# A change to a kernel

A Trainium2 kernel in raw Bass. Each change is traced through the code before it is run; then its result is given, and at the end why.

## The inputs

From the reference program:

~~~python
D_MODEL = 1024
BATCH = 1
SEQ = 512
DEPTH = 2
N_MIXERS = 2
EPS = 1e-6
M_HEADS = 8
M_QK_DIM = D_MODEL // (2 * M_HEADS)
M_V_DIM = D_MODEL // M_HEADS
M_CHUNK = 64
GATE_CAP = 15.0
M_IN = 2 * M_HEADS * M_QK_DIM + M_HEADS * M_V_DIM + D_MODEL + 2 * M_HEADS
A_HEAD_DIM = 64
A_Q_HEADS = D_MODEL // A_HEAD_DIM
A_KV_HEADS = 2
A_GROUP = A_Q_HEADS // A_KV_HEADS
WINDOW = 128
A_BLOCK = 128
A_IN = (A_Q_HEADS + 2 * A_KV_HEADS) * A_HEAD_DIM
D_FF = int(math.ceil(8 * D_MODEL / 3 / 128)) * 128
CONV_W = 3
N_MLSTM_LAYERS = (DEPTH + 1) // 2
N_ATTN_LAYERS = DEPTH // 2
kernel_name = "hybrid_mlstm_swa_sink_convffn"
_drawn_inputs = setup_inputs
def setup_inputs(seed: int = 0) -> dict:
    key = jax.random.key(seed)
    ks = jax.random.split(key, 24)
    nrm = lambda k, shape, s: jax.random.normal(k, shape, jnp.float32) * s
    LM, LA = N_MLSTM_LAYERS, N_ATTN_LAYERS
    f_bias = jnp.broadcast_to(jnp.linspace(3.0, 6.0, M_HEADS), (LM, M_HEADS)) + nrm(ks[2], (LM, M_HEADS), 0.1)
    i_bias = nrm(ks[3], (LM, M_HEADS), 0.1)
    gain = lambda k: 1.0 + nrm(k, (DEPTH, D_MODEL), 0.02)
    return {
        "x": nrm(ks[0], (BATCH, SEQ, D_MODEL), 1.0),
        "m_w_in": nrm(ks[1], (LM, D_MODEL, M_IN), D_MODEL ** -0.5),
        "m_gate_bias": jnp.stack([i_bias, f_bias], axis=1),
        "m_head_norm": 1.0 + nrm(ks[4], (LM, M_HEADS * M_V_DIM), 0.02),
        "m_w_out": nrm(ks[5], (LM, M_HEADS * M_V_DIM, D_MODEL), (M_HEADS * M_V_DIM) ** -0.5),
        "a_w_in": nrm(ks[6], (LA, D_MODEL, A_IN), D_MODEL ** -0.5),
        "a_b_in": nrm(ks[7], (LA, A_IN), 0.02),
        "a_sinks": nrm(ks[8], (LA, A_Q_HEADS), 0.5),
        "a_w_out": nrm(ks[9], (LA, A_Q_HEADS * A_HEAD_DIM, D_MODEL), (A_Q_HEADS * A_HEAD_DIM) ** -0.5),
        "a_b_out": nrm(ks[10], (LA, D_MODEL), 0.02),
        "norm_mix_pre": gain(ks[11]),
        "norm_mix_post": gain(ks[12]),
        "norm_ffn_pre": gain(ks[13]),
        "norm_ffn_post": gain(ks[14]),
        "f_w_up": nrm(ks[15], (DEPTH, D_MODEL, 2 * D_FF), D_MODEL ** -0.5),
        "f_conv_w": nrm(ks[16], (DEPTH, CONV_W, D_FF), CONV_W ** -0.5),
        "f_conv_b": nrm(ks[17], (DEPTH, D_FF), 0.02),
        "f_w_down": nrm(ks[18], (DEPTH, D_FF, D_MODEL), D_FF ** -0.5),
    }
def setup_inputs(seed=0):
    import zlib
    import numpy as np
    out = dict(_drawn_inputs(seed))
    spreads = {}
    factors = {'m_head_norm': 2.68, 'a_sinks': 7.666, 'norm_ffn_post': 3.2, 'f_conv_b': 3.316}
    for name, (base, spread) in spreads.items():
        noise = np.random.default_rng([zlib.crc32(name.encode()), seed]).standard_normal(out[name].shape)
        drawn = base * np.exp(spread * noise) if base else spread * noise
        out[name] = __import__('jax').numpy.asarray(drawn.astype(out[name].dtype))
    for name, factor in factors.items():
        out[name] = (out[name] * factor).astype(out[name].dtype)
    return out
~~~

## The kernel

This version passes the check below. Parts that the changes do not touch are left out, as marked.

~~~python
from contextlib import ExitStack
import concourse.bass as bass
from concourse import mybir
F32 = mybir.dt.float32
F32R = mybir.dt.float32r
BF16 = mybir.dt.bfloat16
ALU = mybir.AluOpType
ACT = mybir.ActivationFunctionType
AX = mybir.AxisListType
P = 128
EPS = 1e-6
GATE_CAP = 15.0
# ... lines 13 to 16 left out
def trunk(nc, x, m_w_in, m_gate_bias, m_head_norm, m_w_out, a_w_in, a_b_in, a_sinks, a_w_out,
          a_b_out, norm_mix_pre, norm_mix_post, norm_ffn_pre, norm_ffn_post, f_w_up, f_conv_w,
          f_conv_b, f_w_down, out):
    S, D = x.shape[1], x.shape[2]
    NB = S // P
    KT = D // P
    FF = f_w_down.shape[1]
    FT = FF // P
    MH = m_gate_bias.shape[2]
    DK, DV = D // (2 * MH), D // MH
    DH = 64
    QH = a_sinks.shape[1]
    KVH = (a_w_in.shape[2] // DH - QH) // 2
# ... lines 30 to 33 left out
    AG = 4
    ASTEPS = QH // AG
    assert NB == 4 and KT == 8 and FT == 22 and MH == 8 and DV == P and DK == 64 and KVH == 2
    QK_UNITS, V_UNITS, O_UNITS = 2 * MH * DK // P, MH * DV * D // (P * D), D // P
    TAIL = 4
    G_GATE = 0
    G_QK = 1
    G_V = G_QK + QK_UNITS
    G_O = G_V + V_UNITS
    G_MOUT = G_O + O_UNITS
    G_UP = [G_MOUT + KT, 0]
# ... lines 45 to 50 stand in the diff
    SLOT = [7] + [n % 4 for n in range(QK_UNITS + V_UNITS + O_UNITS)]
    FFN_SLOTS = [4 + n % 4 for n in range(2 * FT)] + [n % 2 for n in range(FT - TAIL)]
# ... lines 53 to 59 stand in the diff
        return counted(max([q for q in range(g) if SLOT[q] == SLOT[g]], default=-1))
    def counted(g):
        return g + 1 + CREDIT
    with ExitStack() as ctx:
        def sb(name, shape, dt=F32):
            return ctx.enter_context(nc.sbuf_tensor(name, shape, dt))
        def sem(name):
            return ctx.enter_context(nc.semaphore(name))
        ps = ctx.enter_context(nc.psum_tensor("ps", [P, 8, HALF], F32))
# ... lines 69 to 71 left out
        act_hi = sb("act_hi", [P, KT, S], F32R)
        act_lo = sb("act_lo", [P, KT, S], F32R)
# ... lines 74 to 77 left out
        KB = 256
# ... lines 79 to 82 left out
        u_rows = sb("u_rows", [MH, S])
# ... lines 84 to 86 left out
        VECS = 2 * 4 * FT + MH + A_UNITS
# ... lines 88 to 90 left out
        a_bias = vecs[:, 8 * FT + MH:VECS]
# ... lines 92 to 104 left out
        o_sig = arena[:, 16 * KB:32 * KB].rearrange("p (k t) -> p k t", k=KT)
        rows = arena[0:MH, 16 * KB:32 * KB].rearrange("p (r t) -> p r t", r=8)
        qk_t = arena[:, 32 * KB:48 * KB].rearrange("p (k t) -> p k t", k=QK_UNITS)
# ... lines 108 to 113 left out
        gated = arena[:, 32 * KB:36 * KB].rearrange("p (k t) -> p k t", k=KT)
        q_t = arena[:, 0:16 * KB].rearrange("p (k t) -> p k t", k=KT)
        k_t = arena[:, 16 * KB:18 * KB]
        v_t = arena[:, 18 * KB:20 * KB]
        va = arena[:, 20 * KB:22 * KB].rearrange("p (c f) -> p c f", c=NB)
# ... lines 119 to 127 left out
        raw_in = [sem(f"raw_in{i}") for i in range(4)]
        w_hi_done, w_lo_done, w_used = sem("w_hi_done"), sem("w_lo_done"), sem("w_used")
        x_in = [sem(f"x_in{i}") for i in range(NB)]
        gain_in = sem("gain_in")
        vec_in, const_in, bout_in = sem("vec_in"), sem("const_in"), sem("bout_in")
        vec_mm, vec_done = sem("vec_mm"), sem("vec_done")
        out_done = sem("out_done")
        pool_done = sem("pool_done")
        act_chain, dve_chain = sem("act_chain"), sem("dve_chain")
        y_done, rs_post, rs_pre = sem("y_done"), sem("rs_post"), sem("rs_pre")
        yb_done, h_done = sem("yb_done"), sem("h_done")
        zn_done, zt_done, z_hi, z_lo = sem("zn_done"), sem("zt_done"), sem("z_hi"), sem("z_lo")
        cv0, cv1, cv2 = (sem(n) for n in ("cv0", "cv1", "cv2"))
        silu_done, hid_done = sem("silu_done"), sem("hid_done")
        hid_hi, hid_lo = sem("hid_hi"), sem("hid_lo")
        pj_used = sem("pj_used")
        tr_mm, gt_done, dsel_done, dec_mm, kt_mm, kw_done = (
            sem(n) for n in ("tr_mm", "gt_done", "dsel_done", "dec_mm", "kt_mm", "kw_done"))
        v_mm, v_done = sem("v_mm"), sem("v_done")
        row_ready = sem("row_ready")
        row_act = sem("row_act")
        u_mm, e_raw, e_exp, st_mm, w_done, n_mm, num_done, c_done, sq_done = (
            sem(n) for n in ("u_mm", "e_raw", "e_exp", "st_mm", "w_done", "n_mm", "num_done",
                             "c_done", "sq_done"))
        o_tanh, o_done = sem("o_tanh"), sem("o_done")
        fac_dve, fac_act = sem("fac_dve"), sem("fac_act")
        hs_done, ht_mm, gated_done, op_hi, op_lo = (
            sem(n) for n in ("hs_done", "ht_mm", "gated_done", "op_hi", "op_lo"))
# ... lines 156 to 161 stand in the diff
        def products(n):
            last = [G_MOUT + KT, G_DOWN[0] + FT, G_AOUT + KT, G_DOWN[1] + FT][n // NB] - 1
            return (w_used, counted(last)) if n % NB == NB - 1 else (y_done, n - n // NB + 1)
        def block_work(s):
            c, i = s // ASTEPS, s % ASTEPS
            if c < NB:
                return {0: [("out", c - 2, 3), ("y", c - 2), ("turn", "out", c - 1, 0)],
                        1: [("out", c - 1, 0), ("post", c - 2), ("turn", "out", c - 1, 1)],
                        2: [("out", c - 1, 1), ("pre", c - 2), ("turn", "norm", c - 2, 0)],
# ... lines 171 to 175 left out
                    ("pre", NB - 2), ("turn", "norm", NB - 2, 0), ("turn", "norm", NB - 2, 1),
                    ("out", NB - 1, 3), ("y", NB - 1), ("post", NB - 1), ("pre", NB - 1),
                    ("turn", "norm", NB - 1, 0), ("turn", "norm", NB - 1, 1)]
        AT_STEPS = NB * ASTEPS
        WORK = [[w for w in block_work(s) if w[2 if w[0] == "turn" else 1] >= 0]
                for s in range(AT_STEPS + 2)]
        TURNS = [w for ws in WORK for w in ws if w[0] == "turn"]
        def turn_of(what, b, half):
# ... lines 184 to 192 stand in the diff
                    w_lo[:, slot].rearrange("p (k c) -> p k c", k=KT))
        block = ctx.enter_context(nc.Block())
        @block.sync
        def _(sp):
            def load(g, src, dst=None):
                s = SLOT[g] % 4
                dst = raw[:, s] if dst is None else dst
                nc.sync.dma_start(dst, src).then_inc(raw_in[s], 16)
            def load_free(g):
                last = [q for q in range(g) if SLOT[q] % 4 == SLOT[g] % 4]
                if last:
                    sp.wait_ge(w_lo_done, counted(last[-1]))
# ... lines 205 to 209 left out
            for b in range(NB):
# ... lines 211 to 213 left out
                if b == 1:
                    w_k = m_w_in[0].rearrange("(k p) n -> p k n", p=P)
                    wg = raw[:, 3].rearrange("p (k c) -> p k c", k=KT)
# ... lines 217 to 222 left out
            def load_qk(n):
                load_free(G_QK + n)
                load(G_QK + n, w_k[:, :, n * P:(n + 1) * P],
                     raw[:, SLOT[G_QK + n] % 4].rearrange("p (k c) -> p k c", k=KT))
# ... lines 227 to 242 left out
            for j in range(KVH):
                nc.sync.dma_start(
                    vec_rows[MH:MH + KT, 2, j * DH:(j + 1) * DH],
                    a_b_in[0, j * D // 2:(j + 1) * D // 2].rearrange("(t d) -> t d", d=DH))\
                    .then_inc(vec_in, 16)
            nc.sync.dma_start(vec_rows[MH + KT:MH + A_UNITS, 2],
                              a_b_in[0, QH * DH:].rearrange("(c p) -> c p", p=P))\
                .then_inc(vec_in, 16)
            for n in range(4, QK_UNITS):
                load_qk(n)
            VC = 2 * MH * DK
            for n in range(V_UNITS):
                half, kp = n // 4, n % 4
                load_free(G_V + n)
                load(G_V + n, w_k[:, 2 * kp:2 * kp + 2, VC + half * HALF:VC + (half + 1) * HALF],
                     raw[:, SLOT[G_V + n] % 4].rearrange("p (k c) -> p k c", k=2))
            OC = VC + MH * DV
            for n in range(O_UNITS):
                load_free(G_O + n)
                load(G_O + n, w_k[:, :, OC + n * P:OC + (n + 1) * P],
                     raw[:, SLOT[G_O + n] % 4].rearrange("p (k c) -> p k c", k=KT))
            sp.wait_ge(zn_done, NB)
            gains(norm_mix_post[0], norm_ffn_pre[0])
            for k in range(KT):
                load_free(G_MOUT + k)
                load(G_MOUT + k, m_w_out[0, k * P:(k + 1) * P])
            def ffn_loads(l):
                up, down = G_UP[l], G_DOWN[l]
                w_up = f_w_up[l].rearrange("(k p) n -> p k n", p=P)
                for j in range(4):
                    load_free(up + j)
                    tile = FT * (j % 2) + j // 2
                    load(up + j, w_up[:, :, tile * P:(tile + 1) * P],
                         raw[:, j].rearrange("p (k c) -> p k c", k=KT))
                with sp.Fori(1, FT // 2) as i:
                    for j in range(4):
                        sp.wait_ge(w_lo_done, i * 4 + counted(up + j - 4))
                        tile = i * 2 + (FT * (j % 2) + j // 2)
                        nc.sync.dma_start(raw[:, j].rearrange("p (k c) -> p k c", k=KT),
                                          w_up[:, :, bass.ds(tile * P, P)]).then_inc(raw_in[j], 16)
                for j in range(2):
                    load_free(down + j)
                    load(down + j, f_w_down[l, j * P:(j + 1) * P])
                with sp.Fori(1, (FT - TAIL) // 2) as i:
                    for j in range(2):
                        sp.wait_ge(w_lo_done, i * 2 + counted(down + j - 2))
                        nc.sync.dma_start(raw[:, j], f_w_down[l, bass.ds(i * (2 * P) + j * P, P)])\
                            .then_inc(raw_in[j], 16)
                for n in range(FT - TAIL, FT):
                    load_free(down + n)
                    load(down + n, f_w_down[l, n * P:(n + 1) * P])
            ffn_loads(0)
            sp.wait_ge(zn_done, 2 * NB)
            gains(norm_ffn_post[0], norm_mix_pre[1])
            wa = a_w_in[0].rearrange("(k p) n -> p k n", p=P)
# ... lines 298 to 311 stand in the diff
            for k in range(KT):
                load_free(G_AOUT + k)
                load(G_AOUT + k, a_w_out[0, k * P:(k + 1) * P])
            ffn_loads(1)
            sp.wait_ge(zn_done, 4 * NB)
            gains(norm_ffn_post[1], None)
            for b in range(NB):
                sp.wait_ge(h_done, 3 * NB + b + 1)
# ... lines 320 to 322 left out
        def _(pool):
# ... lines 324 to 327 left out
            nc.gpsimd.memset(ones[:], 1.0).then_inc(w_used, CREDIT)
# ... lines 329 to 342 left out
            for n in range(O_UNITS):
                pool.wait_ge(o_tanh, n + 1)
                nc.gpsimd.tensor_scalar(o_sig[:, n], o_sig[:, n], hn_half[:, n:n + 1], hn_half[:, n:n + 1],
                                        ALU.mult, ALU.add).then_inc(o_done, 1)
        @block.scalar
        def _(act):
# ... lines 349 to 353 left out
            def split_hi(g):
                s = SLOT[g]
                act.wait_ge(raw_in[s % 4], landed(g))
                act.wait_ge(w_used, freed(g))
                nc.scalar.copy(w_hi[:, s], raw[:, s % 4]).then_inc(w_hi_done, 1)
            def rsqrt_mean(b, ss):
                dst = stat[:, b % 2, ss + 1:ss + 2]
                link(nc.scalar.activation(dst, stat[:, b % 2, ss:ss + 1], ACT.Ln, scale=1.0 / D,
                                          bias=eps_col[:, 0:1]))
                return nc.scalar.activation(dst, dst, ACT.Exp, scale=-0.5)
# ... lines 364 to 394 left out
            split_hi(G_GATE)
# ... lines 396 to 405 left out
            act.wait_ge(w_used, counted(G_GATE))
# ... lines 407 to 416 left out
            for n in range(4, QK_UNITS):
# ... lines 418 to 450 left out
            for s in range(NS):
# ... lines 452 to 462 left out
                act.wait_ge(w_used, counted(G_O + s))
# ... lines 464 to 471 left out
            for k in range(5, KT):
# ... lines 473 to 496 left out
            def ffn(l):
                up, down = G_UP[l], G_DOWN[l]
                def hi_pair(i, t):
                    for q in range(2):
# ... lines 501 to 503 left out
                        act.wait_ge(w_used, i * 4 + counted(g - 4))
                        nc.scalar.copy(w_hi[:, 4 + s], raw[:, s]).then_inc(w_hi_done, 1)
                def conv(i, t):
                    f = i * 2 + t
                    act.wait_ge(w_used, i * 4 + counted(up + 2 * t))
# ... lines 509 to 528 left out
                with act.Fori(0, (FT - TAIL) // 2 - 1) as i:
                    for j in range(2):
                        act.wait_ge(raw_in[j], i * 16 + landed(down + 2 + j))
                        act.wait_ge(w_used, i * 2 + counted(down + j))
# ... lines 533 to 540 left out
            def ffn_norms(l):
                for b in range(NB):
                    norm_post((2 * l + 1) * NB + b, b, 2 * b)
                    if l == 0:
                        if b == NB - 1:
                            split_hi(G_AIN + 2)
# ... lines 547 to 549 left out
                        if b < 2:
                            split_hi(G_AIN + b)
# ... lines 552 to 555 left out
            for n in range(3, A_UNITS):
                split_hi(G_AIN + n)
            for k in range(2):
                split_hi(G_AOUT + k)
            def probs(s):
                b, blk = s % 2, s // ASTEPS
                lo = P if blk == 0 else 0
                act.wait_ge(mx_done, s + 1)
                for j in range(AG):
                    nc.scalar.activation(sc[:, b, j, lo:], sc[:, b, j, lo:], ACT.Exp,
                                         bias=asm[:, b, 1, j:j + 1], accum_out=asm[:, b, 2, j:j + 1])
                nc.scalar.activation(asm[:, b, 3], asm[:, b, 3], ACT.Exp).then_inc(p_done, 1)
            def turned(s):
                b, blk = s % 2, s // ASTEPS
                act.wait_ge(pt_mm, s + 1)
                lo = P if blk == 0 else 0
                nc.scalar.copy(p_t[:, b, :, lo:], ps[:, 2:4].rearrange("p a (j k) -> p (a j) k", k=2 * P)
                               [:, :, lo:]).then_inc(pt_done, 1)
# ... lines 574 to 588 left out
            for s in range(AT_STEPS + 2):
                if 1 <= s <= AT_STEPS:
                    turned(s - 1)
                if s >= AT_STEPS:
                    for w in sorted(WORK[s], key=lambda w: s == AT_STEPS and w[0] == "y"):
# ... lines 594 to 601 left out
                if s >= 1:
                    for w in WORK[s - 1]:
                        if w[0] in ("y", "post"):
                            work(w)
                if s + 1 < AT_STEPS:
                    probs(s + 1)
                for k in OUT_SPLITS.get(s, []):
                    split_hi(G_AOUT + k)
                for w in WORK[s]:
# ... lines 611 to 616 left out
        def _(dve):
# ... lines 618 to 622 left out
            def split_lo(g):
                s = SLOT[g]
                dve.wait_ge(w_hi_done, g + 1)
                nc.vector.tensor_tensor(w_lo[:, s], raw[:, s % 4], w_hi[:, s].bitcast(F32),
                                        ALU.subtract).then_inc(w_lo_done, 1)
            gains_in = [0]
            def norm_post(n, b, bank, biased=False):
# ... lines 630 to 634 left out
                nc.vector.tensor_tensor(h[:, b], h[:, b], tmp, ALU.add).then_inc(h_done, 1)
            def add_bias(b):
# ... lines 637 to 639 left out
                nc.vector.tensor_tensor(tmp, ps[:, 6:8].rearrange("p a f -> p (a f)"), b_out, ALU.add)\
# ... lines 641 to 658 left out
            nc.vector.memset(C[:], 0.0).then_inc(w_lo_done, CREDIT)
# ... lines 660 to 665 left out
            split_lo(G_GATE)
# ... lines 667 to 669 left out
            split_lo(G_QK)
            norm_lo(2, 2, 4)
            split_lo(G_QK + 1)
            norm_lo(3, 3, 6)
            for n in range(2, 4):
                split_lo(G_QK + n)
# ... lines 676 to 679 left out
            def copy_qk(n):
                dve.wait_ge(w_used, counted(G_QK + n))
                nc.vector.tensor_copy(qk_t[:, n], ps[:, 1 + n % 2]).then_inc(pj_used, 1)
# ... lines 683 to 686 left out
            link(nc.vector.tensor_tensor_scan(rows[:, 3], rows[:, 1], rows[:, 0], 0.0, ALU.add, ALU.max))
            for c in range(NB):
                cs = slice(c * P, (c + 1) * P)
                ins = nc.vector.tensor_tensor_scan(rows[:, 2, cs], rows[:, 1, cs], zrow[:, cs], 0.0,
                                                   ALU.add, ALU.add)
# ... lines 692 to 697 left out
            nc.vector.tensor_tensor(decay[:, 1], u_c[:, :, P - 1], decay[:, 0], ALU.add)\
                .then_inc(row_ready, 1)
            for n in range(1, QK_UNITS):
                if n >= 3:
                    split_lo(G_QK + n + 1)
# ... lines 703 to 711 left out
            split_lo(G_V + 1)
# ... lines 713 to 719 left out
            for n in range(2, V_UNITS):
                split_lo(G_V + n)
# ... lines 722 to 739 left out
            for b in range(NB):
                dve.wait_ge(*values(1, b))
                if b == 1:
                    split_lo(G_O)
                nc.vector.tensor_copy(v_tok[:, b, HALF:], ps[:, 4 + b]).then_inc(v_done, 1)
            def weights(s):
                c, g = s // 2, s % 2
                dve.wait_ge(u_mm, s + 1)
                for t in range(HG):
                    hd = 2 * t + g
                    ins = nc.vector.scalar_tensor_tensor(
                        ew[:, s % 2, t], ps[:, 0, t * P:(t + 1) * P], gt[:, c, 0, hd:hd + 1], causal[:],
                        ALU.add, ALU.min)
# ... lines 753 to 759 left out
            def state(s):
# ... lines 761 to 772 left out
                nc.vector.tensor_tensor(C[pr, :, 0:DV], C[pr, :, 0:DV], new, ALU.add)
                nc.vector.tensor_tensor(C[pr, :, DV], C[pr, :, DV], ps[pr, 5, 8:8 + HG], ALU.add)\
                    .then_inc(c_done, 1)
            def outputs(s):
# ... lines 777 to 783 left out
                else:
# ... lines 785 to 788 left out
                    link(nc.vector.tensor_tensor(dtmp[:, 0], ps[:, 5, 0:HG], dtmp[:, 1], ALU.add))
# ... lines 790 to 794 left out
                else:
                    ins = nc.vector.tensor_tensor(num, intra, itmp[:], ALU.add)
                ins.then_inc(num_done, 1)
                dve.wait_ge(num_done, s + 1)
            def head_factors(n, c0, c1):
                cols = slice(c0 * MH, c1 * MH)
                dve.wait_ge(sq_done, 2 * c1)
                link(nc.vector.reciprocal(fac[:, 0, cols], dm[:, c0:c1].rearrange("p c h -> p (c h)")))
                link(nc.vector.tensor_tensor(fac[:, 2, cols], fac[:, 0, cols], fac[:, 0, cols], ALU.mult))
                nc.vector.tensor_tensor(fac[:, 1, cols], fac[:, 2, cols],
                                        s2[:, c0:c1].rearrange("p c h -> p (c h)"),
# ... lines 806 to 812 left out
            def gate_heads(c, half):
                dve.wait_ge(ht_mm, c + 1)
                dve.wait_ge(o_done, 4 * half + 4)
                ks = slice(4 * half, 4 * half + 4)
                if c >= 1:
                    dve.wait_ge(op_lo, 2 * c - 1 + half)
                nc.vector.tensor_tensor(gated[:, ks], ps[:, 2 * (c % 2) + half]
                                        .rearrange("p (k t) -> p k t", t=P),
                                        o_sig[:, ks, c * P:(c + 1) * P], ALU.mult).then_inc(gated_done, 1)
# ... lines 822 to 827 left out
            for s in range(NS):
                if s >= 1:
                    outputs(s - 1)
                    state(s - 1)
                weights(s)
                weigh(s)
                if s + 1 < NS:
                    split_lo(G_O + s + 1)
            head_factors(1, 0, NB - 1)
            scale_heads(0)
# ... lines 838 to 845 stand in the diff
            gate_heads(0, 1)
            split_lo(G_MOUT + 4)
            gated_lo(0, 1)
            for k in range(5, KT):
                split_lo(G_MOUT + k)
            head_factors(2, NB - 1, NB)
            for c in range(NB):
                if c >= 2:
# ... lines 854 to 856 left out
                else:
                    norm_post(c - 1, c - 1, 4 + 2 * ((c - 1) % 2))
                    if c == NB - 1:
                        split_lo(G_UP[0])
                if c + 1 < NB:
                    gate_heads(c + 1, 0)
                    gate_heads(c + 1, 1)
# ... lines 864 to 870 left out
            for n in range(1, 4):
                split_lo(G_UP[0] + n)
# ... lines 873 to 876 left out
            def ffn(l):
                up, down = G_UP[l], G_DOWN[l]
                def lo_pair(i, t):
                    for q in range(2):
                        s = (2 * t + q) % 4
                        dve.wait_ge(w_hi_done, i * 4 + (up + 2 * t + q + 1))
                        nc.vector.tensor_tensor(w_lo[:, 4 + s], raw[:, s], w_hi[:, 4 + s].bitcast(F32),
                                                ALU.subtract).then_inc(w_lo_done, 1)
                def conv(i, t):
# ... lines 886 to 888 left out
                    nc.vector.scalar_tensor_tensor(cv[:, t, 1:], ps[:, 2 * t, 0:S - 1],
                                                   taps[l][:, 1, bass.ds(f, 1)], cv[:, t, 1:],
                                                   ALU.mult, ALU.add).then_inc(cv1, 1)
                    dve.wait_ge(cv1, i * 2 + n)
                    nc.vector.scalar_tensor_tensor(cv[:, t, 2:], ps[:, 2 * t, 0:S - 2],
                                                   taps[l][:, 0, bass.ds(f, 1)], cv[:, t, 2:],
                                                   ALU.mult, ALU.add).then_inc(cv2, 1)
                    dve.wait_ge(silu_done, i * 2 + n)
                    dve.wait_ge(w_used, i * 4 + counted(up + 2 * t + 1))
# ... lines 898 to 904 left out
                def lo_hid(n):
                    dve.wait_ge(hid_hi, l * FT + n + 1)
                    j = n - (FT - TAIL)
                    hi, lo = (act_hi[:, j], act_lo[:, j]) if j >= 0 else hid_pair[n]
                    nc.vector.tensor_tensor(lo, hid[:, n], hi.bitcast(F32),
                                            ALU.subtract).then_inc(hid_lo, 1)
                for j in range(2):
                    split_lo(down + j)
# ... lines 913 to 916 left out
                with dve.Fori(0, (FT - TAIL) // 2 - 1) as i:
                    for j in range(2):
                        dve.wait_ge(w_hi_done, i * 2 + (down + 2 + j + 1))
                        nc.vector.tensor_tensor(w_lo[:, j], raw[:, j], w_hi[:, j].bitcast(F32),
                                                ALU.subtract).then_inc(w_lo_done, 1)
# ... lines 922 to 926 left out
                for n in range(FT - TAIL, FT):
                    split_lo(down + n)
                    lo_hid(n)
            def ffn_norms(l):
                gains(2 if l == 0 else 1)
                for b in range(NB):
                    norm_post((2 * l + 1) * NB + b, b, 2 * b)
                    if l == 0:
                        if b == NB - 1:
                            split_lo(G_AIN + 2)
                        if b >= 1:
                            norm_lo(2 * NB + b - 1, b - 1, 2 * (b - 1))
                        norm_pre(2 * NB + b, b)
                        if b < 2:
                            split_lo(G_AIN + b)
                if l == 0:
# ... lines 943 to 958 stand in the diff
                lo = P if blk == 0 else 0
                dve.wait_ge(s_mm, s + 1)
                if s >= 2:
                    dve.wait_ge(pt_mm, s - 1)
                for j in range(AG):
                    ins = nc.vector.tensor_tensor_reduce(
                        out=sc[:, b, j, lo:], in0=ps[:, j // 2, (j % 2) * 2 * P + lo:(j % 2 + 1) * 2 * P],
                        in1=band[:, lo:], scale=DH ** -0.5, scalar=sink_cols(s)[:, j:j + 1],
                        op0=ALU.add, op1=ALU.max, accum_out=asm[:, b, 0, j:j + 1])
                link(ins)
                nc.vector.tensor_tensor(asm[:, b, 3], sink_cols(s), asm[:, b, 0], ALU.subtract)
                nc.vector.tensor_scalar(asm[:, b, 1], asm[:, b, 0], -1.0, None, ALU.mult)\
                    .then_inc(mx_done, 1)
            def inverse(s):
                b = s % 2
                dve.wait_ge(p_done, s + 1)
# ... lines 975 to 981 stand in the diff
                    dve.wait_ge(t_mm, turn_of("out", blk - 2, 1) + 1)
                o = o_tok[:, blk % 2].rearrange("p (h d) -> p h d", d=DH)[:, n * AG:(n + 1) * AG]
                nc.vector.tensor_tensor(
                    o, ps[:, 4, 0:AG * DH].rearrange("p (j d) -> p j d", j=AG),
                    asm[:, b, 5].unsqueeze(2).to_broadcast([P, AG, DH]), ALU.mult).then_inc(o_tok_done, 1)
            def turn_lo(b, half):
                n = turns_lo[0]
                turns_lo[0] += 1
                dve.wait_ge(t_hi, n + 1)
                at = (slice(None), slice(4 * half, 4 * half + 4), slice(b * P, (b + 1) * P))
# ... lines 992 to 1014 stand in the diff
                    if w == ("turn", "norm", NB - 2, 0):
                        split_lo(G_UP[1])
                        split_lo(G_UP[1] + 1)
                    if w == ("post", NB - 1):
                        split_lo(G_UP[1] + 2)
                    if w[0] == "turn":
                        turn_lo(w[2], w[3])
                    elif w[0] == "y":
# ... lines 1023 to 1027 left out
            split_lo(G_UP[1] + 3)
# ... lines 1029 to 1031 left out
        def _(pe):
            def three(dst, pairs):
                n = len(pairs)
                for i, (lh, ll, rh, rl) in enumerate(pairs):
                    nc.tensor.matmul(dst, lh, rh, start=(i == 0), stop=False)
                    nc.tensor.matmul(dst, lh, rl, start=False, stop=False)
                    last = nc.tensor.matmul(dst, ll, rh, start=False, stop=(i == n - 1))
                return last
            def project(slot, bank, lo=0, hi=S):
                uh, ul = unit(slot)
                return three(ps[:, bank, lo:hi],
                             [(uh[:, k], ul[:, k], act_hi[:, k, lo:hi], act_lo[:, k, lo:hi])
                              for k in range(KT)])
            def turn_norm(n, b, bank):
                pe.wait_ge(zn_done, n + 1)
                for k in range(KT):
                    ins = nc.tensor.transpose(ps[:, bank + k // 4, (k % 4) * P:(k % 4 + 1) * P],
                                              zn[:, b % 2, k * P:(k + 1) * P], ident[:])
                ins.then_inc(zt_done, 1)
            pe.wait_ge(pool_done, 8)
            turn_norm(0, 0, 0)
            turn_norm(1, 1, 2)
            def gate_or_qk(g, lo, hi):
                pe.wait_ge(z_lo, hi // P)
                pe.wait_ge(w_lo_done, counted(g))
                n = g - G_QK
                if n >= 2:
                    pe.wait_ge(pj_used, n - 1)
                ins = project(SLOT[g], 0 if g == G_GATE else 1 + n % 2, lo, hi)
                if hi == S:
# ... lines 1062 to 1069 stand in the diff
                gate_or_qk(G_QK + n, 0, S)
                if n == 4:
                    pe.wait_ge(vec_in, 16 * (6 + KVH))
                    for r, q in enumerate((4 * FT, 4 * FT, MH + A_UNITS)):
                        ins = nc.tensor.transpose(ps[:, 3, r * 4 * FT:r * 4 * FT + q], vec_rows[0:q, r],
                                                  ident[0:q, 0:q])
                    ins.then_inc(vec_mm, 1)
            def v_unit(n):
                g, half, kp = G_V + n, n // 4, n % 4
                s = SLOT[g]
                pe.wait_ge(w_lo_done, counted(g))
                for b in range(NB):
# ... lines 1082 to 1084 left out
                    for j in range(2):
# ... lines 1086 to 1090 left out
                        ins = nc.tensor.matmul(ps[:, 4 + b], act_lo[:, k, bs], wh, start=False,
                                               stop=(k == KT - 1))
                    if kp == 3 and b < NB - 1:
                        ins.then_inc(v_mm, 1)
                ins.then_inc(w_used, 1)
# ... lines 1096 to 1107 left out
            for n in range(2, V_UNITS):
                c = n - 2
                if c < NB:
                    if c >= 2:
                        pe.wait_ge(kw_done, c - 1)
                    else:
                        pe.wait_ge(pj_used, QK_UNITS)
# ... lines 1115 to 1164 left out
            def turn_heads(c):
# ... lines 1166 to 1171 left out
                for k in range(KT):
# ... lines 1173 to 1179 left out
            for s in range(NS):
                g = G_O + s
                pe.wait_ge(w_lo_done, counted(g))
                if s >= 2:
                    pe.wait_ge(o_tanh, s - 1)
                if s < NS - 1:
                    project(SLOT[g], 6 + s % 2).then_inc(w_used, 1)
                    combine(s)
                    decays(s + 1)
                else:
                    project(SLOT[g], 6 + s % 2, 0, S // 2)
                    combine(s)
                    turn_heads(0)
                    project(SLOT[g], 6 + s % 2, S // 2, S).then_inc(w_used, 1)
            def out_part(c, bank, g0, ks, last):
                cs = slice(c * P, (c + 1) * P)
                for k in ks:
                    s = SLOT[g0 + k]
                    for half in range(2):
                        hs = slice(half * HALF, (half + 1) * HALF)
                        dst = ps[:, bank + half]
                        nc.tensor.matmul(dst, act_hi[:, k, cs], w_hi[:, s, hs], start=(k == 0), stop=False)
                        nc.tensor.matmul(dst, act_hi[:, k, cs], w_lo[:, s, hs], start=False, stop=False)
                        ins = nc.tensor.matmul(dst, act_lo[:, k, cs], w_hi[:, s, hs], start=False,
                                               stop=(k == KT - 1))
                    if last:
                        ins.then_inc(w_used, 1)
                if not last and k == KT - 1:
                    ins.then_inc(y_done, 1)
            def out_block(c, bank, ks):
                for k in ks:
                    pe.wait_ge(op_lo, 2 * c + k // 4 + 1)
                    pe.wait_ge(w_lo_done, counted(G_MOUT + k))
                    out_part(c, bank, G_MOUT, [k], c == NB - 1)
            for c in range(NB):
# ... lines 1215 to 1220 left out
                if c >= 1:
                    turn_norm(NB + c - 1, c - 1, 10 - bank)
                out_block(c, bank, range(6, KT))
            def ffn(l, blocks_done, turn_last):
# ... lines 1225 to 1227 left out
                for n in range(3):
                    pe.wait_ge(w_lo_done, counted(up + n))
                    project(4 + n, n, 0, READY)
# ... lines 1231 to 1233 left out
                for n in range(4):
                    pe.wait_ge(w_lo_done, counted(up + n))
                    project(4 + n, n, READY if n < 3 else 0, S).then_inc(w_used, 1)
                with pe.Fori(1, FT // 2) as i:
                    for t in range(2):
                        pe.wait_ge(hid_done, i * 2 + (l * FT + t + 1))
                        pe.wait_ge(w_lo_done, i * 4 + counted(up + 2 * t))
                        project(4 + 2 * t, 2 * t).then_inc(w_used, 1)
                        pe.wait_ge(w_lo_done, i * 4 + counted(up + 2 * t + 1))
                        project(5 + 2 * t, 2 * t + 1).then_inc(w_used, 1)
                def down_part(s, pair, b, half, start, stop):
                    bs = slice(b * P, (b + 1) * P)
                    hs = slice(half * HALF, (half + 1) * HALF)
                    dst = ps[:, 2 * b + half]
                    hi, lo = pair
                    nc.tensor.matmul(dst, hi[:, bs], w_hi[:, s, hs], start=start, stop=False)
                    nc.tensor.matmul(dst, hi[:, bs], w_lo[:, s, hs], start=False, stop=False)
                    return nc.tensor.matmul(dst, lo[:, bs], w_hi[:, s, hs], start=False, stop=stop)
                for j in range(2):
                    pe.wait_ge(w_lo_done, counted(down + j))
# ... lines 1254 to 1259 left out
                    ins.then_inc(w_used, 1)
                with pe.Fori(0, (FT - TAIL) // 2 - 1) as i:
                    for j in range(2):
                        pe.wait_ge(w_lo_done, i * 2 + counted(down + 2 + j))
# ... lines 1264 to 1267 left out
                        ins.then_inc(w_used, 1)
                for b in range(NB):
                    for s in range(TAIL):
                        if b == 0:
                            n = FT - TAIL + s
                            pe.wait_ge(w_lo_done, counted(down + n))
# ... lines 1274 to 1276 left out
                                            s == TAIL - 1)
                        if b == NB - 1:
                            ins.then_inc(w_used, 1)
                        if s == 1 and b >= 2 and l == 0:
                            turn_norm(2 * NB + b - 2, b - 2, 2 * (b - 2))
                    if b < NB - 1:
                        ins.then_inc(y_done, 1)
            def norm_blocks(n):
# ... lines 1285 to 1315 stand in the diff
                    dst = ps[:, j // 2, (j % 2) * 2 * P + lo:(j % 2 + 1) * 2 * P]
                    ins = nc.tensor.matmul(dst, q_t[pr, t, blk * P:(blk + 1) * P],
                                           k_t[pr, (blk - 1) * P + lo:(blk + 1) * P], start=True, stop=True)
                ins.then_inc(s_mm, 1)
            def turn_probs(s):
                b, blk = s % 2, s // ASTEPS
                pe.wait_ge(p_done, s + 1)
                if s >= 1:
                    pe.wait_ge(pt_done, s)
                for j in range(AG):
                    for kb in range(1 if blk == 0 else 0, 2):
                        ins = nc.tensor.transpose(ps[:, 2 + j // 2, ((j % 2) * 2 + kb) * P:
                                                     ((j % 2) * 2 + kb + 1) * P],
# ... lines 1329 to 1335 stand in the diff
                    pe.wait_ge(o_tok_done, s)
                else:
                    pe.wait_ge(va_done, 1)
                for j in range(AG):
                    for kb in range(1 if blk == 0 else 0, 2):
                        ins = nc.tensor.matmul(ps[:, 4, j * DH:(j + 1) * DH],
                                               p_t[:, b, j, kb * P:(kb + 1) * P],
                                               va[:, blk - 1 + kb, g * DH:(g + 1) * DH],
                                               start=(kb == 0 or blk == 0), stop=(kb == 1))
                ins.then_inc(pv_mm, 1)
            def turn(what, b, half):
                n = turn_of(what, b, half)
                if what == "out":
                    pe.wait_ge(o_tok_done, (b + 1) * ASTEPS)
                else:
                    pe.wait_ge(zn_done, 3 * NB + b + 1)
                free = [q for q in range(n) if turn_bank(q) == turn_bank(n)]
                if free:
                    pe.wait_ge(t_lo, free[-1] + 1)
                src = o_tok[:, b % 2] if what == "out" else zn[:, b % 2]
                for k in range(4):
# ... lines 1357 to 1377 stand in the diff
                        b, q = w[1], w[2]
                        pe.wait_ge(t_lo, turn_of("out", b, q // 2) + 1)
# ... lines 1380 to 1394 stand in the diff
_INS = ["x", "m_w_in", "m_gate_bias", "m_head_norm", "m_w_out", "a_w_in", "a_b_in", "a_sinks",
        "a_w_out", "a_b_out", "norm_mix_pre", "norm_mix_post", "norm_ffn_pre", "norm_ffn_post",
        "f_w_up", "f_conv_w", "f_conv_b", "f_w_down"]
def kernel(**inputs):
    import numpy as np
    import concourse.bacc as bacc
    from concourse.bass_utils import run_bass_kernel_spmd
    nc = bacc.Bacc("TRN2", target_bir_lowering=False, num_devices=1)
# ... lines 1403 to 1413 left out
~~~

## The check

Each version is built for the chip and then run in the instruction-level simulator with its race detector on. The run must end, and the outputs must be finite and agree with the reference within bounds. A version can fail by a data race, a semaphore race, a deadlock, NaN or inf, wrong values, a read of memory that it has not written, or a refusal by the build. The simulator fills memory that was never written with NaN and refuses most reads of bytes that still belong to an earlier tile. The race detector takes semaphore waits and drains, with what follows from them, as order. Queue order serves between TensorE's matmuls and transposes, except in the row-tile case below; on another engine it does not order a compute instruction's write after an earlier compute instruction's read, whatever the distance. It also counts as data races, when nothing orders them, two engines on one PSUM bank and 32-partition quadrant, reads included; two matmuls from different row tiles of one tiling mode into one bank and quadrant; and two Pool instructions in which different Q7 cores both read or both write the same 16 partitions, the cores being counted from each operand's start partition. A wait on an engine's compute instruction covers its earlier compute instructions. Most reads of SBUF or PSUM bytes last written under another tensor's name are refused, padding included.

## Change 1, to the kernel above

~~~diff
--- before.py
+++ after.py
@@ -45,6 +45,7 @@
     G_DOWN = [G_UP[0] + 2 * FT, 0]
     G_AIN = G_DOWN[0] + FT
     A_UNITS = (QH + 2 * KVH) * DH // P
+    A_TILE = [0, 1, 2, 3, KT, KT + 1, 4, 5, 6, 7]
     G_AOUT = G_AIN + A_UNITS
     G_UP[1] = G_AOUT + KT
     G_DOWN[1] = G_UP[1] + 2 * FT
@@ -53,7 +54,9 @@
     FFN_SLOTS += list(range(4, 4 + TAIL))
     SLOT += [(k + 4) % 8 for k in range(KT)] + FFN_SLOTS
     SLOT += [n % 4 for n in range(A_UNITS)] + [4, 5, 6, 7, 2, 3, 0, 1] + FFN_SLOTS
-    DMAS = [2 if q == G_GATE or G_AIN <= q < G_AIN + KT else 1 for q in range(len(SLOT))]
+    DMAS = [1] * len(SLOT)
+    for q in [G_GATE] + [G_AIN + n for n in range(A_UNITS) if A_TILE[n] < KT]:
+        DMAS[q] = 2
     def landed(g):
         return 16 * sum(DMAS[q] for q in range(g + 1) if SLOT[q] % 4 == SLOT[g] % 4)
     def freed(g):
@@ -156,6 +159,7 @@
         va_mm, va_done, s_mm, mx_done, p_done, pt_mm, pt_done, pv_mm, o_tok_done = (
             sem(n) for n in ("va_mm", "va_done", "s_mm", "mx_done", "p_done", "pt_mm", "pt_done",
                              "pv_mm", "o_tok_done"))
+        qb_mm = sem("qb_mm")
         t_mm, t_hi, t_lo, inv_done = sem("t_mm"), sem("t_hi"), sem("t_lo"), sem("inv_done")
         def values(half, b):
             return (w_used, counted(G_V + 4 * half + 3)) if b == NB - 1 else (v_mm, 3 * half + b + 1)
@@ -184,9 +188,10 @@
             return TURNS.index(("turn", what, b, half))
         def turn_bank(n):
             return 5 if n < len(TURNS) - 6 else n - (len(TURNS) - 6)
-        def a_bank(n):
-            return n % 3 if n < A_UNITS - 1 else 5
-        OUT_SPLITS = {0: [2, 3], 1: [4], 2: [5], 3: [6, 7]}
+        def a_bank(n, part):
+            return n % 3 if n < 6 else (3, 5, 6, 7)[n - 6] if part == 0 else (5, 6, 7, 5)[n - 6]
+        GROUPS = [0, 2, 1, 3]
+        OUT_SPLITS = {0: [2, 3], 1: [4], 2: [5], 3: [6], 4: [7]}
         LAST = TURNS[-2:]
         def unit(slot):
             return (w_hi[:, slot].rearrange("p (k c) -> p k c", k=KT),
@@ -298,14 +303,15 @@
             for n in range(A_UNITS):
                 load_free(G_AIN + n)
                 dst = raw[:, SLOT[G_AIN + n] % 4].rearrange("p (k c) -> p k c", k=KT)
-                if n < KT:
+                t = A_TILE[n]
+                if t < KT:
                     s = SLOT[G_AIN + n] % 4
                     for j in range(KVH):
-                        c0 = (n + 8 * j) * DH
+                        c0 = (t + 8 * j) * DH
                         nc.sync.dma_start(dst[:, :, j * DH:(j + 1) * DH], wa[:, :, c0:c0 + DH])\
                             .then_inc(raw_in[s], 16)
                 else:
-                    load(G_AIN + n, wa[:, :, n * P:(n + 1) * P], dst)
+                    load(G_AIN + n, wa[:, :, t * P:(t + 1) * P], dst)
             sp.wait_ge(zn_done, 3 * NB)
             gains(norm_mix_post[1], norm_ffn_pre[1])
             nc.sync.dma_start(b_out, a_b_out[0].partition_broadcast(P)).then_inc(bout_in, 16)
@@ -838,8 +844,8 @@
             scale_heads(1)
             split_lo(G_MOUT)
             outputs(NS - 1)
+            gate_heads(0, 0)
             split_lo(G_MOUT + 1)
-            gate_heads(0, 0)
             gated_lo(0, 0)
             for k in range(2, 4):
                 split_lo(G_MOUT + k)
@@ -943,16 +949,21 @@
                     norm_lo(3 * NB - 1, NB - 1, 2 * (NB - 1))
             ffn(0)
             ffn_norms(0)
-            def add_a_bias(n):
-                dve.wait_ge(w_used, counted(G_AIN + n))
-                nc.vector.tensor_scalar([*[q_t[:, m] for m in range(KT)], k_t, v_t][n], ps[:, a_bank(n)],
-                                        a_bias[:, n:n + 1], None, ALU.add).then_inc(pj_used, 1)
-            for n in range(A_UNITS - 1):
+            def add_a_bias(n, part=0, lo=0, hi=S):
+                if n >= 6 and part == 0:
+                    dve.wait_ge(qb_mm, n - 5)
+                else:
+                    dve.wait_ge(w_used, counted(G_AIN + n))
+                t = A_TILE[n]
+                dst = [*[q_t[:, m] for m in range(KT)], k_t, v_t][t]
+                nc.vector.tensor_scalar(dst[:, lo:hi], ps[:, a_bank(n, part), lo:hi],
+                                        a_bias[:, t:t + 1], None, ALU.add).then_inc(pj_used, 1)
+            for n in range(6):
                 if n >= 2:
                     split_lo(G_AIN + n + 1)
                 add_a_bias(n)
             def sink_cols(s):
-                n = s % ASTEPS
+                n = GROUPS[s % ASTEPS]
                 return sink[:, n * AG:(n + 1) * AG]
             def masked_max(s):
                 b, blk = s % 2, s // ASTEPS
@@ -975,7 +986,7 @@
                 link(nc.vector.tensor_tensor(asm[:, b, 4], asm[:, b, 2], asm[:, b, 3], ALU.add))
                 nc.vector.reciprocal(asm[:, b, 5], asm[:, b, 4]).then_inc(inv_done, 1)
             def normalised(s):
-                b, blk, n = s % 2, s // ASTEPS, s % ASTEPS
+                b, blk, n = s % 2, s // ASTEPS, GROUPS[s % ASTEPS]
                 dve.wait_ge(pv_mm, s + 1)
                 dve.wait_ge(inv_done, s + 1)
                 if n == 0 and blk >= 2:
@@ -992,23 +1003,28 @@
                 nc.vector.tensor_tensor(act_lo[at], ps[:, turn_bank(n)].rearrange("p (k t) -> p k t", t=P),
                                         act_hi[at].bitcast(F32), ALU.subtract).then_inc(t_lo, 1)
             turns_lo = [0]
-            split_lo(G_AOUT)
+            split_lo(G_AIN + 7)
             masked_max(0)
-            split_lo(G_AOUT + 1)
+            for n in range(6, A_UNITS):
+                if n < 8:
+                    split_lo(G_AIN + n + 2)
+                add_a_bias(n, 0, 0, P)
+            dve.wait_ge(va_mm, 1)
+            nc.vector.tensor_copy(va[:].rearrange("p c f -> p (c f)"), ps[:, 4]).then_inc(va_done, 1)
             for s in range(AT_STEPS + 2):
                 if s < AT_STEPS:
                     inverse(s)
                 if s + 1 < AT_STEPS:
                     masked_max(s + 1)
-                if s == 0:
-                    add_a_bias(A_UNITS - 1)
-                    dve.wait_ge(va_mm, 1)
-                    nc.vector.tensor_copy(va[:].rearrange("p c f -> p (c f)"), ps[:, 4])\
-                        .then_inc(va_done, 1)
                 if 1 <= s <= AT_STEPS:
                     normalised(s - 1)
+                if s == 0:
+                    for k in range(2):
+                        split_lo(G_AOUT + k)
                 for k in OUT_SPLITS.get(s, []):
                     split_lo(G_AOUT + k)
+                if s < 4:
+                    add_a_bias(6 + s, 1, P, S)
                 if s == 1:
                     gains(2)
                 for w in WORK[s]:
@@ -1062,8 +1078,8 @@
                     ins.then_inc(w_used, 1)
             turn_norm(2, 2, 4)
             gate_or_qk(G_GATE, 0, 2 * P)
+            turn_norm(3, 3, 6)
             gate_or_qk(G_QK, 0, 2 * P)
-            turn_norm(3, 3, 6)
             gate_or_qk(G_GATE, 2 * P, S)
             gate_or_qk(G_QK, 2 * P, S)
             for n in range(1, QK_UNITS):
@@ -1285,31 +1301,30 @@
                 pe.wait_ge(z_lo, NB + n)
             ffn(0, norm_blocks, lambda: turn_norm(2 * NB - 1, NB - 1, 6))
             for n, lo, hi in [(0, 0, 2 * P), (1, 0, 2 * P), (2, 0, 3 * P), (0, 2 * P, S),
-                              (1, 2 * P, S), (2, 3 * P, S)] + [(n, 0, S) for n in range(3, A_UNITS - 1)]:
+                              (1, 2 * P, S), (2, 3 * P, S)] + [(n, 0, S) for n in range(3, 6)]:
                 g = G_AIN + n
                 pe.wait_ge(z_lo, 2 * NB + hi // P)
                 pe.wait_ge(w_lo_done, counted(g))
                 if n >= 3:
                     pe.wait_ge(pj_used, QK_UNITS + n - 2)
-                ins = project(SLOT[g], a_bank(n), lo, hi)
+                ins = project(SLOT[g], a_bank(n, 0), lo, hi)
                 if hi == S:
                     ins.then_inc(w_used, 1)
                 elif n < 2:
                     turn_norm(2 * NB + 2 + n, 2 + n, 4 + 2 * n)
             def turn_values():
-                pe.wait_ge(pj_used, QK_UNITS + A_UNITS)
+                pe.wait_ge(pj_used, QK_UNITS + 6)
                 for c in range(NB):
                     ins = nc.tensor.transpose(ps[:, 4, c * P:(c + 1) * P], v_t[:, c * P:(c + 1) * P],
                                               ident[:])
                 ins.then_inc(va_mm, 1)
             def scores(s):
-                blk, n = s // ASTEPS, s % ASTEPS
+                blk, n = s // ASTEPS, GROUPS[s % ASTEPS]
                 g = n * AG // KT
                 pr = slice(g * DH, (g + 1) * DH)
                 if s >= 1:
                     pe.wait_ge(mx_done, s)
-                else:
-                    pe.wait_ge(pj_used, QK_UNITS + A_UNITS - 1)
+                pe.wait_ge(pj_used, QK_UNITS + (5 if s < 2 else A_UNITS if s < 6 else A_UNITS + 4))
                 lo = P if blk == 0 else 0
                 for j in range(AG):
                     t = (n * AG + j) % KT
@@ -1329,7 +1344,7 @@
                                                   sc[:, b, j, kb * P:(kb + 1) * P], ident[:])
                 ins.then_inc(pt_mm, 1)
             def mix(s):
-                b, blk, n = s % 2, s // ASTEPS, s % ASTEPS
+                b, blk, n = s % 2, s // ASTEPS, GROUPS[s % ASTEPS]
                 g = n * AG // KT
                 pe.wait_ge(pt_done, s + 1)
                 if s >= 1:
@@ -1357,21 +1372,18 @@
                     ins = nc.tensor.transpose(ps[:, turn_bank(n), k * P:(k + 1) * P],
                                               src[:, (4 * half + k) * P:(4 * half + k + 1) * P], ident[:])
                 ins.then_inc(t_mm, 1)
-            def project_values(half):
-                g = G_AIN + A_UNITS - 1
-                if half == 0:
-                    pe.wait_ge(w_lo_done, counted(g))
-                ins = project(SLOT[g], 5, half * S // 2, (half + 1) * S // 2)
-                if half == 1:
-                    ins.then_inc(w_used, 1)
             scores(0)
-            project_values(0)
+            for n in range(6, A_UNITS):
+                pe.wait_ge(w_lo_done, counted(G_AIN + n))
+                project(SLOT[G_AIN + n], a_bank(n, 0), 0, P).then_inc(qb_mm, 1)
+            turn_values()
             for s in range(AT_STEPS + 2):
                 if s + 1 < AT_STEPS:
                     scores(s + 1)
-                if 1 <= s <= AT_STEPS:
+                mix_first = s < AT_STEPS - 1
+                if 1 <= s and mix_first:
                     mix(s - 1)
-                for w in WORK[s]:
+                for i, w in enumerate(WORK[s]):
                     if w[0] == "turn" and w not in LAST:
                         turn(*w[1:])
                     if w[0] == "out":
@@ -1380,15 +1392,17 @@
                         if q == 0:
                             if b == 0:
                                 pe.wait_ge(w_lo_done, counted(G_AOUT + KT - 1))
+                                pe.wait_ge(pj_used, QK_UNITS + A_UNITS + 4)
                             else:
                                 pe.wait_ge(yb_done, b)
                         out_part(b, 6, G_AOUT, range(2 * q, 2 * q + 2), b == NB - 1)
-                if s == 0:
-                    project_values(1)
+                    if i == 0 and s <= AT_STEPS and not mix_first:
+                        mix(s - 1)
+                if s < 4:
+                    pe.wait_ge(pj_used, QK_UNITS + A_UNITS + s // 3)
+                    project(SLOT[G_AIN + 6 + s], a_bank(6 + s, 1), P, S).then_inc(w_used, 1)
                 if s < AT_STEPS:
                     turn_probs(s)
-                if s == 0:
-                    turn_values()
             def turned_blocks(n):
                 pe.wait_ge(t_lo, len(TURNS) - 2 * (NB - n))
             ffn(1, turned_blocks, lambda: [turn(*w[1:]) for w in LAST])
~~~

### Trace

1. The diff in order.
- `A_TILE` reorders the ten attention units: units 0-3 are tiles 0-3, units 4 and 5 are k (tile 8) and v (tile 9), units 6-9 are tiles 4-7. `DMAS` follows it.
- New semaphore `qb_mm`.
- `a_bank(n, part)`: units 6-9 use banks 3,5,6,7 for columns 0:128, then 5,6,7,5 for 128:512.
- `GROUPS = [0,2,1,3]`; `OUT_SPLITS` moves unit 7 to s=4.
- Sync loads use `t`.
- DVE: `gate_heads(0, 0)` precedes `split_lo(G_MOUT + 1)`; `add_a_bias` has parts; the va copy and splits move.
- PE: `turn_norm(3,3,6)` is earlier; scores, mix and the projections are reordered; the mix comes after the first work item at s=15 and s=16.

2. Loads. Does `landed` match? Units 4 and 5 have t=8,9, so each is one DMA and counts 1. The other eight have t<8, two DMAs, and count 2. The k columns are 1024:1152 and v 1152:1280, inside A_IN=1280. The bias column is `a_bias[:, t:t + 1]`, so values stay with their tile.

3. Early PE move. `turn_norm(3,3,6)` needs `zn_done` 4. The call it now precedes, `gate_or_qk(G_QK, 0, 2 * P)`, has hi<S and increments nothing, so no engine can be waiting on it. Banks 6,7 are not the project banks 0 and 1. No cycle arises.

4. `gate_heads(0, 0)` moved. It waits for `ht_mm` 1 and `o_done` 4. PE reaches `turn_heads(0)` after `w_lo_done` of G_O+7 and `combine(7)`. The printed PE waits on `counted(G_MOUT + k)` come only in `out_block`. Part of the ACT order and of `turn_heads` is left out, but `gated_lo(0, 0)` still follows the split. Nothing printed makes ht_mm 1 depend on that split.

5. First six units. Write Q for QK_UNITS in `pj_used`. Unit 3 goes to bank 0 after Q+1, unit 4 to bank 1 after Q+2, unit 5 to bank 2 after Q+3: each waits for its bank's reader. `scores(0)` waits for Q+5, so tiles 0-3 and k are written, and banks 0,1 have been read. Only bank 2 may still be under DVE, and scores does not touch it. `turn_values` waits for Q+6, so v_t is complete. Bank 4 was last a norm turn, covered by `z_lo` 2*NB+4.

6. Part 0 of units 6-9. PE writes banks 3,5,6,7 with `qb_mm` 1..4; DVE waits `n - 5` = 1..4. The earlier users of these banks are the FFN down sums and norm turns, closed by the same `z_lo` wait. DVE makes split 7, masked_max(0), split 8, add 6, split 9, add 7, add 8, add 9. PE needs split 9 only for unit 9, after unit 6 has let add 6 go. ACT's split_hi of units 8 and 9 needs `w_used` of units 4 and 5, already given. A_OUT 0 needs raw 0 after split_lo(8), and A_OUT 1 needs raw 1 after split_lo(9); neither DVE split depends on those ACT splits. No cycle.

7. Could `turn_probs(0)` collide with DVE's read of bank 3? Before it, PE at s=0 executes `pe.wait_ge(pj_used, QK_UNITS + A_UNITS + s // 3)`, Q+10: all four part 0 adds are finished. The same wait frees banks 5,6,7 for part 1.

8. Part 1.
- s=0: unit 6, bank 5, Q+10.
- s=1: unit 7, bank 6. s=2: unit 8, bank 7.
- s=3: unit 9, bank 5 again, waits for Q+11, which is add (6, 1).

DVE waits `w_used` of the unit each time, and PE increments it in unit order. The first `turn("out", 0, 0)` is at s=4 in bank 5. It waits for `o_tok_done` 4, which is normalised(3) on DVE at s=4, behind add (9, 1) at s=3. A wait on an engine's compute instruction covers its earlier compute instructions, so the bank is clear. Output bank 6 starts at s=5 with a wait for Q+14.

9. Is q ready for each score? Steps 0,1 use groups 0 and 2: both tiles 0-3, halves g=0 and g=1. Steps 2,3 use tiles 4-7 in block 0, columns 0:128, with Q+10. Steps 4,5 use tiles 0-3. Step 6 is tiles 4-7 in block 1 and waits for Q+14; it is issued at PE s=5 and DVE adds end at s=3. The last step, 15, is group 3. Sink, normalised, mix and scores all go through `GROUPS`.

10. Group 0 then 2 switches row tiles between consecutive scores into banks 0,1. The Trainium skill's PSUM page says different row tiles must not write one bank together. `pe.wait_ge(mx_done, s)` stands, and mx_done s follows `s_mm` s, so the earlier matmuls are complete.

11. act_hi as projection input: part 1 reads columns 128:512 until s=3. The first turned block overwrites after `t_mm`, issued at s=4 behind those matmuls; the TensorE page has matmuls finish in program order.

12. Weight slots. A_OUT 4,5,6,7 take slots 2,3,0,1 after units 6,7,8,9, whose `w_used` comes at PE s=0,1,2,3. ACT splits them at s=1,2,3,4, each waiting on `freed`. DVE's w_lo follows through w_hi_done. DVE split order stays 6,7,8,9, A_OUT 0..7, matching the counters. Output block 0 waits for all eight at s=5, and unit 7 is split at s=4.

13. va: bank 4 is copied to va with `va_done`; mix(0) waits for it before writing bank 4. In the loop, s=0 DVE needs p_done 1 and s_mm 2, and PE `scores(1)` needs only mx_done 1: both progress. At s=1 mix(0) needs pt_done 1 from ACT's turned(0), also free.

14. Late mix. At s=15 and 16 the mix follows item i=0, so those lists must be non-empty and item 0 of s=16 must not be a turn of output block 3, which needs o_tok_done 16. Those lists are left out. By the printed pattern s=16 still owes out(2, 3), whose inputs were turned at s=13; at s=15 the analogous pieces are out(2, 2) or a norm turn for block 1, neither needing mix(14). With such an item first, normalised(14) and (15) merely wait a little longer. At s=17 no mix is due. The last six turns use banks 0-5; bank 4 goes to LAST[0], behind normalised(15).

15. Every printed hazard has a closing wait. The riskiest new access is unit 6's part 0 in bank 3, shared with `turn_probs`, closed by the Q+10 wait; next is bank 5's reuse at s=3 and s=4, closed by Q+11 and o_tok_done. The remaining risk is the hidden work lists at s=15 and s=16. The forecast is a pass.

Verdict before the run: it passes the check (chance of passing: 86 in 100).

### Result

The version passed the check.

## Why change 1 passed

A near version failed with a data race:

~~~text
PsumBankConflict: PSUM bank conflict (core 0): DVE READ(ps) and the earlier PE WRITE(ps) both use PSUM bank 3, partitions 0-31, and nothing orders them: the earlier instruction is PE instruction #3368 and engine DVE is only synchronized with PE instructions through #3364.
Prior Instruction I-5133 :  PE Matmult out=[dt.float32@ps_set+1920:[[4096, 128], [1, 128]]] in=[dt.float32@ident_set:[[128, 128], [1, 128]], dt.float32@arena_set+7552:[[16400, 128], [1, 128]]] start_tensor_calc=True stop_tensor_calc=True is_transpose=True tile_size=(128, 128) tile_position=(0, 0)  update:S[pt_mm]++1
[cut]
~~~

From that version to this one:

~~~diff
--- before.py
+++ after.py
@@ -190,5 +190,5 @@
             return 5 if n < len(TURNS) - 6 else n - (len(TURNS) - 6)
         def a_bank(n, part):
-            return n % 3 if n < 6 else (3, 5, 6, 7)[n - 6] if part == 0 else (5, 6, 7, 3)[n - 6]
+            return n % 3 if n < 6 else (3, 5, 6, 7)[n - 6] if part == 0 else (5, 6, 7, 5)[n - 6]
         GROUPS = [0, 2, 1, 3]
         OUT_SPLITS = {0: [2, 3], 1: [4], 2: [5], 3: [6], 4: [7]}
@@ -1400,5 +1400,5 @@
                         mix(s - 1)
                 if s < 4:
-                    pe.wait_ge(pj_used, QK_UNITS + A_UNITS)
+                    pe.wait_ge(pj_used, QK_UNITS + A_UNITS + s // 3)
                     project(SLOT[G_AIN + 6 + s], a_bank(6 + s, 1), P, S).then_inc(w_used, 1)
                 if s < AT_STEPS:
~~~

The easiest place to break is bank 3. Unit 6 puts columns 0:128 there, and `turn_probs` later writes banks 2 and 3 with no wait of its own on `pj_used`; at `s=0` its waits do not cover unit 6's first-part add. At `s=0` the wait `pj_used >= QK_UNITS + A_UNITS + s // 3` (18) covers all four first-part adds. After that no second part uses bank 3: `(5, 6, 7, 5)` sends unit 9 to bank 5. That reuse is ordered at `s=3` by a count of 19, which is `add_a_bias(6, 1, P, S)`, the last reader of bank 5.

The near version sent unit 9's second part to bank 3. PE then went straight from that projection to `turn_probs(3)`, whose waits are `p_done` and `pt_done`, while DVE's add waited only for `w_used`. The message gives DVE synchronised through #3364 and the conflict with #3368, a transpose that updates `pt_mm`. Each step of block 0 makes four transposes in `turn_probs`, and only the last updates `pt_mm`, so #3364 is likely the projection's last matmul. Offset 1920 is in bank 3 (1536 to 2047). The message does not name the add; it is the likely reader.

The deciding rule is in the check and in the Trainium skill's PSUM page: two engines on one bank and quadrant need ordering, reads included.

On a chip. No chip run of this version is shown, and a pass in the simulator leaves that open.

The trace in hindsight. The forecast was right. Steps 7 and 8 decided it: the count of QK_UNITS + A_UNITS before `turn_probs(0)`, and bank 5 reused only after the count one higher. Step 7 asked about bank 3 only for the first parts; it did not say that the projection at `s=3` is followed directly by `turn_probs(3)`, the pair the near version exposed. Step 14 rested on left-out work lists for `s=15` and `s=16`, and step 4 partly on left-out ACT and `turn_heads` lines; the pass settles both for the simulator.

To carry over. When a projection is split and its later part is given a PSUM bank, check the next writer of that bank on PE as well as the previous reader: its waits must cover the other engine's read of the new part.
